# A change to a kernel

A Trainium2 kernel in Tile for eight cores. Each change is traced through the code before it is run; then its result is given, and at the end why.

## The inputs

From the reference program:

~~~python
D_MODEL = 1024
BATCH = 1
SEQ = 512
DEPTH = 2
N_A_LAYERS = DEPTH // 2
N_B_LAYERS = DEPTH - N_A_LAYERS
GDN_HEADS = 8
GDN_DK = 128
GDN_DV = 128
GDN_QK_WIDTH = GDN_HEADS * GDN_DK
GDN_V_WIDTH = GDN_HEADS * GDN_DV
GDN_CONV = 4
GDN_CHUNK = 64
GDN_IN_WIDTH = 2 * GDN_QK_WIDTH + 2 * GDN_V_WIDTH + 2 * GDN_HEADS
FOX_HEADS = 16
FOX_HD = 64
FOX_WIDTH = FOX_HEADS * FOX_HD
FOX_QBLOCK = 128
KV_WIDTH = 2 * FOX_WIDTH + FOX_HEADS
D_FF = int(math.ceil(8 * D_MODEL / 3 / 256) * 256)
RMS_EPS = 1e-6
kernel_name = "yoco_gdn_fox_hybrid"
_drawn_inputs = setup_float32
def setup_float32(seed: int = 0) -> dict:
    key = jax.random.key(0)
    ks = jax.random.split(key, 20)
    f32 = jnp.float32
    def w(k, shape, fan_in):
        return jax.random.normal(k, shape, f32) * (fan_in ** -0.5)
    def gain(k, shape):
        return 1.0 + 0.1 * jax.random.normal(k, shape, f32)
    x = jax.random.normal(ks[0], (BATCH, SEQ, D_MODEL), f32)
    a_init = jax.random.uniform(ks[9], (N_A_LAYERS, GDN_HEADS), f32, 1.0, 16.0)
    dt = jnp.exp(jax.random.uniform(ks[10], (N_A_LAYERS, GDN_HEADS), f32, math.log(1e-3), math.log(0.1)))
    return {
        "x": x,
        "pre_mix_norm": gain(ks[1], (DEPTH, D_MODEL)),
        "post_mix_norm": gain(ks[2], (DEPTH, D_MODEL)),
        "pre_ffn_norm": gain(ks[3], (DEPTH, D_MODEL)),
        "post_ffn_norm": gain(ks[4], (DEPTH, D_MODEL)),
        "w_ffn_in": w(ks[5], (DEPTH, D_MODEL, 2 * D_FF), D_MODEL),
        "w_ffn_out": w(ks[6], (DEPTH, D_FF, D_MODEL), D_FF),
        "gdn_w_in": w(ks[7], (N_A_LAYERS, D_MODEL, GDN_IN_WIDTH), D_MODEL),
        "gdn_conv": w(ks[8], (N_A_LAYERS, GDN_CONV, 2 * GDN_QK_WIDTH + GDN_V_WIDTH), GDN_CONV),
        "gdn_a_log": jnp.log(a_init),
        "gdn_dt_bias": dt + jnp.log(-jnp.expm1(-dt)),
        "gdn_out_norm": gain(ks[11], (N_A_LAYERS, GDN_DV)),
        "gdn_w_out": w(ks[12], (N_A_LAYERS, GDN_V_WIDTH, D_MODEL), GDN_V_WIDTH),
        "kv_norm": gain(ks[13], (D_MODEL,)),
        "w_kv": w(ks[14], (D_MODEL, KV_WIDTH), D_MODEL),
        "b_forget": 2.0 + 0.5 * jax.random.normal(ks[15], (FOX_HEADS,), f32),
        "fox_w_q": w(ks[16], (N_B_LAYERS, D_MODEL, FOX_WIDTH), D_MODEL),
        "fox_w_o": w(ks[17], (N_B_LAYERS, FOX_WIDTH, D_MODEL), FOX_WIDTH),
    }
def setup_float32(seed=0):
    import zlib
    import numpy as np
    out = dict(_drawn_inputs(seed))
    spreads = {}
    factors = {}
    for name, (base, spread) in spreads.items():
        noise = np.random.default_rng([zlib.crc32(name.encode()), seed]).standard_normal(out[name].shape)
        drawn = base * np.exp(spread * noise) if base else spread * noise
        out[name] = __import__('jax').numpy.asarray(drawn.astype(out[name].dtype))
    for name, factor in factors.items():
        out[name] = (out[name] * factor).astype(out[name].dtype)
    return out
def setup_inputs():
    return {k: jnp.asarray(v).astype(jnp.bfloat16) for k, v in setup_float32(0).items()}
~~~

## The kernel

This version passes the check below. Parts that the changes do not touch are left out, as marked.

~~~python
import math
import ml_dtypes
import numpy as np
import concourse.bass as bass
from concourse import mybir
CORES = [list(range(8))]
ALU = mybir.AluOpType
DepClass = mybir.DependencyClass
ACTF = mybir.ActivationFunctionType
AX = mybir.AxisListType.X
BF = mybir.dt.bfloat16
F32 = mybir.dt.float32
EPS = 1e-6
NEG = -1e30
LEVELS = [1, 2, 4, 8, 16, 32, 64]
# ... lines 16 to 24 left out
def _constants():
# ... lines 26 to 28 left out
    for s in LEVELS:
# ... lines 30 to 34 left out
def kernel(tc, ins, outs):
    nc = tc.nc
    out = outs[0]
    PE, V, S, G, Q = nc.tensor, nc.vector, nc.scalar, nc.gpsimd, nc.sync
# ... lines 39 to 42 left out
    with tc.sbuf_pool(name="sb", bufs=1) as pool, tc.sbuf_pool(name="wk", bufs=2) as work, tc.sbuf_pool(name="one", bufs=1) as one, tc.psum_pool(name="pa", bufs=4) as pa, tc.psum_pool(name="pb", bufs=4) as pb:
        def sb(name, shape, dt=BF):
            return pool.tile(shape, dt, name=name)
        def wk(tag, shape, dt=BF):
            return work.tile(shape, dt, name=tag, tag=tag)
        turn = [0]
        def bank(which=None, bf=False):
            if which is None:
                which = turn[0]
                turn[0] ^= 1
            shape, dt = ([128, 1024], BF) if bf else ([128, 512], F32)
            return (pb.tile(shape, dt, name="psb", tag="psb") if which else pa.tile(shape, dt, name="psa", tag="psa"))
        def bankb(which=None):
            return bank(which, True)
        xs = wk("hg", [128, 4, 1024])
        for b in range(4):
            Q.dma_start(out=xs[:, b, :], in_=ins["x"][0][b * 128:(b + 1) * 128])
        identt = sb("identt", [128, 128])
        S.dma_start(out=identt[:], in_=id_d[:, :])
        ident = identt[:]
        rows = sb("rows", [128, 128])
        S.dma_start(out=rows[0:16], in_=ins["pre_mix_norm"][:, :].rearrange("l (k p) -> (l k) p", p=128))
        pid = Q.partition_id()
        win = ins["gdn_w_in"][0].rearrange("(k p) c -> p k c", p=128)
        wqkvz = sb("wqkvz", [128, 8, 512])
        def load_w(j):
            Q.dma_start(out=wqkvz[:, :, j * 128:(j + 1) * 128], in_=win[:, :, bass.ds(pid * 128 + j * 1024, 128)])
# ... lines 70 to 73 left out
        gsc = sb("gsc", [128, 2])
        Q.dma_start(out=gsc[:, 0:1], in_=ins["gdn_a_log"][:, :].partition_broadcast(128).rearrange("q a b -> q (a b)"))
        Q.dma_start(out=gsc[:, 1:2], in_=ins["gdn_dt_bias"][:, :].partition_broadcast(128).rearrange("q a b -> q (a b)"))
# ... lines 77 to 83 left out
        maskB = cb[:, 128:256]
        lmask = [cb[:, 256 + 64 * i:320 + 64 * i] for i in range(7)]
        o1 = 256 + 64 * 7
        m1t = cb[:, o1:o1 + 64]
        trib = cb[:, o1 + 64:o1 + 192]
        for j in (0, 2, 3):
            load_w(j)
        for i, nm in enumerate(["post_mix_norm", "pre_ffn_norm", "post_ffn_norm"]):
            Q.dma_start(out=rows[16 * i + 16:16 * i + 32], in_=ins[nm][:, :].rearrange("l (k p) -> (l k) p", p=128))
        Q.dma_start(out=rows[64:72], in_=ins["kv_norm"][:].rearrange("(k p) -> k p", p=128))
# ... lines 94 to 120 left out
        wo = one.tile([128, 8, 1024], BF, name="wo", tag="wo")
        Q.dma_start(out=wo[:], in_=ins["fox_w_o"][0].rearrange("(k p) c -> p k c", p=128))
        def order(after, before, cls=DepClass.NoSync):
            tc.add_manual_dep(after.ins, before.ins.name, mybir.DependencyInfo(cls, mybir.DependencyReason.DATA), reason="order")
        acts, tables = [], []
        def act(*a, **kw):
            i = S.activation(*a, **kw)
            if tables:
                order(i, tables[-1])
            acts.append(i)
            return i
        def table(name):
            t = S.preload_act_table_set(name)
            for i in acts:
                order(t, i)
            if tables:
                order(t, tables[-1])
            acts.clear()
            tables.append(t)
        LNEXP, SILU = "natural_log_exp_and_others", "silu_and_others"
        table(LNEXP)
        epst = sb("epst", [128, 2], F32)
        V.memset(epst[:, 0:1], EPS)
        V.memset(epst[:, 1:2], math.log(128.0 ** -0.5))
        eps = epst[:, 0:1]
        onesb_t = sb("onesb", [128, 128])
        V.memset(onesb_t[:], 1.0)
        onesb = onesb_t[:]
        onesf_t = sb("onesf", [128, 128], F32)
        V.memset(onesf_t[:], 1.0)
        onesf = onesf_t[:]
        cpad = sb("cpad", [128, 3, 515])
        V.memset(cpad[:, :, 0:3], 0.0)
        normf = sb("normf", [128, 72], F32)
        def nbc(i):
            return normf[:, i * 8:i * 8 + 8].unsqueeze(2).to_broadcast([128, 8, 64])
        PRE_MIX, POST_MIX, PRE_FFN, POST_FFN, KVN = 0, 2, 4, 6, 8
        def v3(t):
            return t[:].rearrange("p (k t) -> p k t", k=8)
        def ch(i):
            return slice(i * 128, (i + 1) * 128)
        def all_gather(dst, src, pattern="R p k t -> S p k (R t)"):
            with tc.collective(replica_groups=CORES, shared_outs=[dst], sems=1) as cc:
                (s,) = cc.sems
                inc = cc.remote_dma_broadcast_einops(dst, src, remote_sem=s, repeat=pattern)
                cc.wait_inc(s, inc, acquire=[dst])
        def all_to_all(dst, src):
            with tc.collective(replica_groups=CORES, shared_outs=[dst], sems=1) as cc:
                (s,) = cc.sems
                inc = cc.remote_dma_broadcast_einops(dst, src, remote_sem=s, rearrange="R p S f -> S p R f")
                cc.wait_inc(s, inc, acquire=[dst])
        def rstd_of(src, tag):
            sq = wk("sq", [128, 512])
            act(sq[:], src, ACTF.Square)
            ss = bank()
            for k in range(8):
                PE.matmul(ss[:, 0:64], onesb, sq[:, k * 64:(k + 1) * 64], start=(k == 0), stop=(k == 7))
            rs = wk("rs", [128, 64], F32)
            act(rs[:], ss[:, 0:64], ACTF.Ln, bias=eps, scale=1.0 / 1024)
            act(rs[:], rs[:], ACTF.Exp, scale=-0.5)
            return rs
        def residual(xin, fps, wi, name):
            fw = wk("fw", [128, 512], F32)
            V.tensor_tensor(v3(fw), v3(fps), nbc(wi), ALU.mult)
            rs = rstd_of(fps[:], name)
            V.tensor_tensor(v3(fw), v3(fw), rs[:].unsqueeze(1).to_broadcast([128, 8, 64]), ALU.mult)
            xo = sb(name, [128, 512], F32)
            V.tensor_tensor(xo[:], fw[:], xin[:], ALU.add)
            return xo
        def normed(xin, wi, name):
            h = sb(name, [128, 512])
            rs = rstd_of(xin[:], name)
            if wi is None:
                V.tensor_tensor(v3(h), v3(xin), rs[:].unsqueeze(1).to_broadcast([128, 8, 64]), ALU.mult)
            else:
                xw = wk("xw", [128, 512], F32)
                V.tensor_tensor(v3(xw), v3(xin), nbc(wi), ALU.mult)
                V.tensor_tensor(v3(h), v3(xw), rs[:].unsqueeze(1).to_broadcast([128, 8, 64]), ALU.mult)
            return h
        def gathered(h, name):
# ... lines 201 to 335 stand in the diff
        U = sb("U", [128, 512])
# ... lines 337 to 447 stand in the diff
                if i == 0:
# ... lines 449 to 483 stand in the diff
        bff = sb("bff", [128, 2], F32)
        V.tensor_copy(bff[:], bfg[:])
        xtp = bankb(1)
        for k in range(8):
            PE.transpose(xtp[:, k * 64:(k + 1) * 64], xq[:, ch(k)], ident[0:64, 0:64])
        x0 = sb("x0", [128, 512], F32)
        V.tensor_copy(x0[:], xtp[:, 0:512])
        def out_proj(o_, w_, name):
            oall = sb(name, [128, 8, 64])
            all_to_all(oall[:], v3(o_))
            p_ = bank()
            for c in range(8):
                for h in range(8):
                    PE.matmul(p_[:, c * 64:(c + 1) * 64], w_[:, h, c * 128:(c + 1) * 128], oall[:, h, :], start=(h == 0), stop=(h == 7))
            return p_
        def ffn(l, xin, wpre, wpost, name):
            h = normed(xin, wpre, "h" + name)
            hT = gathered(h, "hg" + name)
            ac = one.tile([128, 3, 512], BF, name="act", tag="act")
            table(SILU)
            for m, (f0, fn) in enumerate(FT):
                gp, up_ = bank(), bank()
                for p_, off in ((gp, 0), (up_, 352)):
                    for k in range(8):
                        PE.matmul(p_[0:fn, :], wgu[l][:, k, off + f0:off + f0 + fn], hT[:, k, :], start=(k == 0), stop=(k == 7))
                sg = wk("sg", [128, 512])
                act(sg[0:fn], gp[0:fn, :], ACTF.Silu)
                V.tensor_tensor(ac[0:fn, m, :], sg[0:fn], up_[0:fn, :], ALU.mult)
            table(LNEXP)
            fp = bank()
            for pc in range(4):
                fs = one.tile([128, 8, 128], BF, name="fs%d" % pc, tag="fs%d" % pc)
                fr = one.tile([128, 8, 128], BF, name="fr%d" % pc, tag="fr%d" % pc)
                for c2 in range(2):
                    c = pc * 2 + c2
                    p_ = bank()
                    for m, (f0, fn) in enumerate(FT):
                        PE.matmul(p_[:], w2[l][0:fn, m, c * 128:(c + 1) * 128], ac[0:fn, m, :], start=(m == 0), stop=(m == 2))
                    (V.tensor_copy if c2 == 0 else S.copy)(fs[:, :, c2 * 64:(c2 + 1) * 64], tok3(p_[:]))
                all_to_all(fr[:], fs[:])
                for r in range(8):
                    PE.matmul(fp[:, pc * 128:(pc + 1) * 128], ident, fr[:, r, :], start=(r == 0), stop=(r == 7))
            return residual(xin, fp, wpost, "x" + name)
        mixA = out_proj(og, wout, "oallA")
        x1 = residual(x0, mixA, POST_MIX, "x1")
        x2 = ffn(0, x1, PRE_FFN, POST_FFN, "A")
        for k in range(8):
            V.tensor_scalar(wk_[:, k, :], wk_[:, k, :], normf[:, 64 + k:65 + k], None, ALU.mult)
            V.tensor_scalar(wv_[:, k, :], wv_[:, k, :], normf[:, 64 + k:65 + k], None, ALU.mult)
            V.tensor_scalar(wf_[:, k, :], wf_[:, k, :], normf[:, 64 + k:65 + k], None, ALU.mult)
            V.tensor_scalar(wq_[:, k, :], wq_[:, k, :], normf[:, 8 + k:9 + k], None, ALU.mult)
        ka = [sb("ka%d" % h, [128, 512]) for h in range(2)]
        qa = [sb("qa%d" % h, [128, 512]) for h in range(2)]
        for h in range(2):
            G.memset(ka[h][:], 0.0)
            G.memset(qa[h][:], 1.0)
        xh = normed(x2, None, "xh")
        hB = gathered(xh, "hB")
        fps = bank()
        for j in range(4):
            for k in range(8):
                PE.matmul(fps[:, 2 * j:2 * j + 2], hB[:, k, j * 128:(j + 1) * 128], wf_[:, k, :], start=(k == 0), stop=(k == 7))
        fl = sb("fl", [128, 4, 8], F32)
        fv, fa, ff = [fl[:, i, :].rearrange("p (j h) -> p j h", h=2) for i in range(3)]
        V.tensor_tensor(fv, fps[:, 0:8].rearrange("p (j h) -> p j h", h=2), bff[:].unsqueeze(1).to_broadcast([128, 4, 2]), ALU.add)
        act(fl[:, 1, :], fl[:, 0, :], ACTF.Abs)
        act(fl[:, 1, :], fl[:, 1, :], ACTF.Exp, scale=-1.0)
        act(fl[:, 1, :], fl[:, 1, :], ACTF.Ln, bias=1.0)
        V.scalar_tensor_tensor(fl[:, 2, :], fl[:, 0, :], 0.0, fl[:, 1, :], ALU.min, ALU.subtract)
        cps = bank()
        for j in range(4):
            PE.matmul(cps[:, 2 * j:2 * j + 2], tri, ff[:, j, :], start=True, stop=(j == 0))
            for jj in range(j):
                PE.matmul(cps[:, 2 * j:2 * j + 2], onesf, ff[:, jj, :], start=False, stop=(jj == j - 1))
        nck = sb("nck", [128, 8], F32)
        V.tensor_scalar(nck[:], cps[:, 0:8], -1.0, None, ALU.mult)
        spl = sb("spl", [128, 8, 3])
        rem = sb("rem", [128, 8], F32)
        V.tensor_copy(spl[:, :, 0], nck[:])
        V.tensor_tensor(rem[:], nck[:], spl[:, :, 0], ALU.subtract)
        V.tensor_copy(spl[:, :, 1], rem[:])
        V.tensor_tensor(rem[:], rem[:], spl[:, :, 1], ALU.subtract)
        V.tensor_copy(spl[:, :, 2], rem[:])
        augp = bank()
        for h in range(2):
            a0 = 64 - 64 * h
            for j in range(4):
                PE.matmul(augp[a0:a0 + 3, ch(j)], spl[:, 2 * j + h, :], ident, start=True, stop=True)
            V.tensor_copy(ka[h][a0:a0 + 3, :], augp[a0:a0 + 3, :])
        kp, qp2 = bank(), bank()
# ... lines 574 to 577 left out
        for h in range(2):
            hs = slice(64 * h, 64 * h + 64)
            V.tensor_copy(ka[h][hs, :], kp[hs, :])
            act(qa[h][hs, :], qp2[hs, :], ACTF.Copy, scale=0.125)
        vp = bank()
        for j in range(4):
            for k in range(8):
                PE.matmul(vp[:, ch(j)], hB[:, k, j * 128:(j + 1) * 128], wv_[:, k, :], start=(k == 0), stop=(k == 7))
# ... lines 586 to 589 left out
        for i in range(4):
            for h in range(2):
                n = 128 * (i + 1)
                sp = bank()
                PE.matmul(sp[:, 0:n], qa[h][:, ch(i)], ka[h][:, 0:n], start=True, stop=False)
                PE.matmul(sp[:, ch(i)], ident, maskA, start=False, stop=True)
                V.tensor_reduce(mx[:, 2 * i + h:2 * i + h + 1], sp[:, 0:n], AX, ALU.max)
                V.tensor_scalar(Dm[:, h, ch(i)], ident, mx[:, 2 * i + h:2 * i + h + 1], -1.0, ALU.mult, ALU.mult)
        pT = [[sb("pT%d%d" % (h, j), [128, 512 - 128 * j]) for j in range(4)] for h in range(2)]
        for j in range(4):
            for h in range(2):
                n = 512 - 128 * j
                tp = bank()
                PE.matmul(tp[:, 0:n], ka[h][:, ch(j)], qa[h][:, 128 * j:512], start=True, stop=False)
                PE.matmul(tp[:, 0:n], onesb, Dm[:, h, 128 * j:512], start=False, stop=False)
                PE.matmul(tp[:, 0:128], ident, maskB, start=False, stop=True)
                act(pT[h][j][:], tp[:, 0:n], ACTF.Exp)
        po, psu = bank(), bank()
        for h in range(2):
            hs = slice(64 * h, 64 * h + 64)
            for j in range(4):
                PE.matmul(po[hs, 128 * j:512], va[:, j, hs], pT[h][j][:], start=(j == 0), stop=(j == 3))
            for j in range(4):
                PE.matmul(psu[hs, 128 * j:512], onesb[:, 0:64], pT[h][j][:], start=(j == 0), stop=(j == 3))
        lns = wk("lnr", [128, 512], F32)
        act(lns[:], psu[:], ACTF.Ln)
        rns = wk("lnr", [128, 512], F32)
        act(rns[:], lns[:], ACTF.Exp, scale=-1.0)
        of = sb("of", [128, 512])
        V.tensor_tensor(of[:], po[:], rns[:], ALU.mult)
# ... lines 620 to 624 left out
        xo = bankb()
        for k in range(8):
            a0 = 64 * (k // 4)
            PE.transpose(xo[a0:a0 + 64, (k % 4) * 128:(k % 4) * 128 + 128], xb[:, k * 64:(k + 1) * 64], ident)
        fo = sb("fo", [128, 512])
        V.tensor_copy(fo[:], xo[:, 0:512])
        fa_ = wk("hg", [128, 8, 512])
        all_gather(fa_[:], fo[:], "R p f -> S p R f")
        for hf in range(2):
            Q.dma_start(out=out[0].rearrange("(r t) d -> t r d", r=8)[:, :, hf * 512:(hf + 1) * 512], in_=fa_[64 * hf:64 * hf + 64, :, :])
~~~

## The check

Each version is built for the chip and then run in the instruction-level simulator with its race detector on. The run must end, and the outputs must be finite and agree with the reference within bounds. A version can fail by a data race, a semaphore race, a deadlock, NaN or inf, wrong values, a read of memory that it has not written, or a refusal by the build. The simulator fills memory that was never written with NaN and refuses most reads of bytes that still belong to an earlier tile. Tile gives a tile its slot at its first write; tiles of one tag take their slots in the order in which the code first writes them, while other ready work may be reordered; a deadlock over slots is found when the kernel is built.

## Change 1, to the kernel above

~~~diff
--- before.py
+++ after.py
@@ -201,135 +201,176 @@
             t = wk("hg", [128, 8, 512])
             all_gather(t[:], v3(h))
             return t
+        def tok3(ap):
+            return ap.rearrange("p (r t) -> p r t", r=8)
+        def half(t, s, which):
+            return t.rearrange("p (n two s) -> p n two s", two=2, s=s)[:, :, which, :]
+        def ns(ap, s):
+            return ap.rearrange("p (n s) -> p n s", s=s)
+        def bc128(c):
+            return c.to_broadcast([128, 128])
+        def colb(c):
+            return c.unsqueeze(2).to_broadcast([128, 4, 128])
         zz = sb("zz", [128, 512])
         V.memset(zz[:], 0.0)
+        Ws = [[sb("W%d_%d" % (i, j), [128, 256]) for i in range(1, 7)] for j in range(2)]
+        for i in range(6):
+            for j in range(2):
+                G.memset(Ws[j][i][:], 0.0)
         def warm(n):
             for _ in range(n):
                 w_ = bank(1)
                 PE.matmul(w_[:], zz[:, 0:128], zz[:], start=True, stop=True)
-        warm(12)
-        nps = bankb(1)
-        PE.transpose(nps[:, 0:16], rows[0:16, :], ident[0:16, 0:16])
-        V.tensor_copy(normf[:, 0:16], nps[:, 0:16])
-        ssx = sb("ssx", [128, 4, 4], F32)
+        manual = tc.manual_schedule(engines={mybir.EngineType.PE, mybir.EngineType.Activation, mybir.EngineType.DVE})
+        manual.__enter__()
         junk = [one.tile([128, 512], BF, name="junk%d" % i, tag="junk%d" % i) for i in range(2)]
         hA = wk("hg", [128, 8, 512])
-        for hf in range(2):
-            tps = [bankb(0) for _ in range(2)]
+        ssx = sb("ssx", [128, 4, 4], F32)
+        identft = sb("identf", [128, 128], F32)
+        identf = identft[:]
+        V.tensor_copy(identf, ident)
+        T = [sb("T%d" % i, [128, 256]) for i in range(2)]
+        X = [sb("X%d" % i, [128, 256]) for i in range(2)]
+        def stats(b):
+            act(junk[0][:], xs[:, b, 0:512], ACTF.Square, accum_out=ssx[:, 0, b:b + 1])
+            V.tensor_tensor_reduce(junk[1][:], xs[:, b, 512:1024], xs[:, b, 512:1024], 1.0, 0.0, ALU.mult, ALU.add, ssx[:, 1, b:b + 1])
+        def xpose(hf, tps):
             for b in (2 * hf, 2 * hf + 1):
-                sa, sv, rr = [ssx[:, i, b:b + 1] for i in range(3)]
-                act(junk[0][:], xs[:, b, 0:512], ACTF.Square, accum_out=sa)
-                V.tensor_tensor_reduce(junk[1][:], xs[:, b, 512:1024], xs[:, b, 512:1024], 1.0, 0.0, ALU.mult, ALU.add, sv)
-                V.tensor_scalar(sv, sv, 1.0 / 1024, EPS, ALU.mult, ALU.add)
-                act(rr, sa, ACTF.Ln, bias=sv, scale=1.0 / 1024)
-                act(rr, rr, ACTF.Exp, scale=-0.5)
-                V.tensor_scalar(xs[:, b, :], xs[:, b, :], rr, None, ALU.mult)
                 for k in range(8):
                     c0 = (k % 4) * 256 + (b % 2) * 128
                     PE.transpose(tps[k // 4][:, c0:c0 + 128], xs[:, b, ch(k)], ident)
-            for k in range(8):
+        def evac(hf, tps):
+            for k in (0, 4, 1, 5, 2, 6, 3, 7):
                 src = tps[k // 4][:, (k % 4) * 256:(k % 4) * 256 + 256]
                 dst = hA[:, k, hf * 256:hf * 256 + 256]
                 if k < 4:
                     V.tensor_scalar(dst, src, normf[:, k:k + 1], None, ALU.mult)
                 else:
                     act(dst, src, ACTF.Copy, scale=normf[:, k:k + 1])
-        def tok3(ap):
-            return ap.rearrange("p (r t) -> p r t", r=8)
+        warm(5)
+        nps = bankb(1)
+        PE.transpose(nps[:, 0:16], rows[0:16, :], ident[0:16, 0:16])
+        stats(0)
+        V.tensor_copy(normf[:, 0:16], nps[:, 0:16])
+        tps0 = [bankb(0) for _ in range(2)]
+        xpose(0, tps0)
+        evac(0, tps0)
+        tps1 = [bankb(0) for _ in range(2)]
+        xpose(1, tps1)
+        stats(1)
+        evac(1, tps1)
+        stats(2)
+        stats(3)
+        rr = ssx[:, 2, :]
+        V.tensor_tensor(rr, ssx[:, 0, :], ssx[:, 1, :], ALU.add)
+        act(rr, rr, ACTF.Ln, bias=eps, scale=1.0 / 1024)
+        act(rr, rr, ACTF.Exp, scale=-0.5)
+        def proj(j, which):
+            p_ = bank(which)
+            def mms(ks):
+                for k in ks:
+                    PE.matmul(p_[:], wqkvz[:, k, ch(j)], hA[:, k, :], start=(k == 0), stop=(k == 7))
+            return p_, mms
+        kproj, kmm = proj(1, 0)
+        kmm(range(8))
         cps_ = bankb(1)
         PE.transpose(cps_[:, 0:13], rowc[0:13, :], ident[0:13, 0:13])
         ctf = sb("ctf", [128, 13], F32)
         V.tensor_copy(ctf[:], cps_[:, 0:13])
         onf = ctf[:, 12:13]
+        cdiag = sb("cdiag", [128, 12, 128])
+        for j in (4, 5, 6, 7):
+            V.tensor_scalar(cdiag[:, j, :], ident, ctf[:, j:j + 1], None, ALU.mult)
+        for j in (0, 1, 2, 3, 8, 9, 10, 11):
+            G.tensor_scalar(cdiag[:, j, :], ident, ctf[:, j:j + 1], None, ALU.mult)
+        rsp = bank(0)
+        for i in range(4):
+            PE.matmul(rsp[:, ch(i)], bc128(rr[:, i:i + 1]), identf, start=True, stop=True)
+        rsb = sb("rsb", [128, 512], F32)
+        act(rsb[:], rsp[:], ACTF.Copy)
         ba = bank(1)
         for j in range(4):
             for k in range(8):
                 PE.matmul(ba[:, 2 * j:2 * j + 2], hA[:, k, ch(j)], wba[:, k, :], start=(k == 0), stop=(k == 7))
-        def proj(j):
-            p_ = bank(j != 1)
-            for k in range(8):
-                PE.matmul(p_[:], wqkvz[:, k, ch(j)], hA[:, k, :], start=(k == 0), stop=(k == 7))
-            return p_
-        kproj = proj(1)
-        cdiag = sb("cdiag", [128, 12, 128])
-        for j in (4, 5, 6, 7, 0, 1, 2, 3, 8, 9, 10, 11):
-            (V if j // 4 == 1 else G).tensor_scalar(cdiag[:, j, :], ident, ctf[:, j:j + 1], None, ALU.mult)
+        gsf = sb("gsf", [128, 4], F32)
+        V.tensor_copy(gsf[:, 0:2], gsc[:])
+        act(gsf[:, 2:3], gsf[:, 0:1], ACTF.Exp)
+        nega, dtb = gsf[:, 2:3], gsf[:, 1:2]
+        bav = ba[:, 0:8].rearrange("p (j c) -> p c j", c=2)
+        sm = sb("sm", [128, 18, 4], F32)
+        vv = sm[:, 0:2, :]
+        sp2 = sm[:, 2:4, :]
+        spb, spa = sm[:, 2, :], sm[:, 3, :]
+        g, lnb, beta, nG, eG, ekd, egl, be, Gc, Gb = [sm[:, i, :] for i in range(6, 16)]
+        V.tensor_tensor(vv, bav, rr.unsqueeze(1).to_broadcast([128, 2, 4]), ALU.mult)
+        V.tensor_scalar(vv[:, 0, :], vv[:, 0, :], -1.0, None, ALU.mult)
+        V.tensor_scalar(vv[:, 1, :], vv[:, 1, :], dtb, None, ALU.add)
+        act(sp2, vv, ACTF.Abs)
+        act(sp2, sp2, ACTF.Exp, scale=-1.0)
+        act(sp2, sp2, ACTF.Ln, bias=1.0)
+        V.tensor_tensor(cpad[:, 1, 3:515], kproj[:], rsb[:], ALU.mult)
         trif = sb("trif", [128, 128], F32)
-        G.tensor_copy(trif[:], trib)
+        V.tensor_copy(trif[:], trib)
         tri = trif[:]
-        identft = sb("identf", [128, 128], F32)
-        G.tensor_copy(identft[:], ident)
-        identf = identft[:]
+        V.scalar_tensor_tensor(sp2, vv, 0.0, sp2, ALU.max, ALU.add)
+        V.tensor_scalar(g, spa, nega, -1.0, ALU.mult, ALU.mult)
+        V.tensor_scalar(lnb, spb, -1.0, None, ALU.mult)
+        qproj, qmm = proj(0, 1)
+        qmm(range(3))
         def conv(j, which):
             p_ = bank(which)
             for i in range(4):
                 PE.matmul(p_[:], cdiag[:, 4 * j + i, :], cpad[:, j, i:i + 512], start=(i == 0), stop=(i == 3))
             return p_
-        def sigm(src, name):
-            e = wk("sg_e", [128, 512], F32)
-            act(e[:], src, ACTF.Exp, scale=-1.0)
-            act(e[:], e[:], ACTF.Ln, bias=1.0)
-            sg = wk("sg_s", [128, 512])
-            act(sg[:], e[:], ACTF.Exp, scale=-1.0)
-            return sg
-        def conv_silu(j, p_, which, halves=1):
-            V.tensor_copy(cpad[:, j, 3:515], p_[:])
-            c_ps = conv(j, which)
-            sg = sigm(c_ps[:], "sg%d" % j)
-            c_ = sb("cv%d" % j, [128, 512])
-            V.tensor_tensor(c_[:], c_ps[:], sg[:], ALU.mult)
-            return c_
-        def l2n(c_, j, which):
-            sq = wk("sq", [128, 512])
-            V.tensor_tensor(sq[:], c_[:], c_[:], ALU.mult)
-            p_ = bank(which)
-            PE.matmul(p_[:], onesb, sq[:], start=True, stop=True)
-            lnr = wk("lnr", [128, 512], F32)
-            act(lnr[:], p_[:], ACTF.Ln, bias=eps)
-            rn = wk("rn", [128, 512])
-            if j == 0:
-                act(rn[:], lnr[:], ACTF.Exp, scale=-0.5, bias=epst[:, 1:2])
-            else:
-                act(rn[:], lnr[:], ACTF.Exp, scale=-0.5)
-            t = sb("qk%d" % j, [128, 512])
-            V.tensor_tensor(t[:], c_[:], rn[:], ALU.mult)
-            return t
-        ck = conv_silu(1, kproj, 0)
-        gsf = sb("gsf", [128, 4], F32)
-        V.tensor_copy(gsf[:, 0:2], gsc[:])
-        act(gsf[:, 2:3], gsf[:, 0:1], ACTF.Exp)
-        V.tensor_scalar(gsf[:, 2:3], gsf[:, 2:3], -1.0, None, ALU.mult)
-        nega, dtb = gsf[:, 2:3], gsf[:, 1:2]
-        bav = ba[:, 0:8].rearrange("p (j c) -> p c j", c=2)
-        sm = sb("sm", [128, 16, 4], F32)
-        vv = sm[:, 0:2, :]
-        sp2 = sm[:, 2:4, :]
-        y2 = sm[:, 4:6, :]
-        spb, spa = sm[:, 2, :], sm[:, 3, :]
-        g, lnb, beta, nG, eG, ekd, egl, be = [sm[:, i, :] for i in range(6, 14)]
-        V.tensor_scalar(vv[:, 0, :], bav[:, 0, :], -1.0, None, ALU.mult)
-        V.tensor_scalar(vv[:, 1, :], bav[:, 1, :], dtb, None, ALU.add)
-        act(sp2, vv, ACTF.Abs)
-        act(sp2, sp2, ACTF.Exp, scale=-1.0)
-        act(sp2, sp2, ACTF.Ln, bias=1.0)
-        V.scalar_tensor_tensor(sp2, vv, 0.0, sp2, ALU.max, ALU.add)
-        V.tensor_scalar(g, spa, nega, None, ALU.mult)
-        V.tensor_scalar(lnb, spb, -1.0, None, ALU.mult)
+        sg_ = {}
+        def sig1(src, n):
+            sg_[n] = (wk("sg_e", [128, 512], F32), wk("sg_s", [128, 512]))
+            act(sg_[n][0][:], src, ACTF.Exp, scale=-1.0)
+        def sig2(n):
+            act(sg_[n][0][:], sg_[n][0][:], ACTF.Ln, bias=1.0)
+        def sig3(n):
+            act(sg_[n][1][:], sg_[n][0][:], ACTF.Exp, scale=-1.0)
+            return sg_[n][1]
+        convk = conv(1, 0)
         gps = bank(1)
         PE.matmul(gps[:, 0:4], tri, g, start=True, stop=True)
         PE.matmul(gps[:, 4:8], onesf, g, start=True, stop=True)
+        V.tensor_tensor(Gb, gps[:, 0:4], lnb, ALU.add)
         V.tensor_scalar(nG, gps[:, 0:4], -1.0, None, ALU.mult)
-        def bc128(c):
-            return c.to_broadcast([128, 128])
+        V.tensor_copy(Gc, gps[:, 0:4])
+        V.tensor_tensor(ekd, gps[:, 4:8], nG, ALU.add)
+        qmm(range(3, 5))
+        sig1(convk[:], "k")
+        sig2("k")
         growb = bank(0)
         for i in range(4):
-            PE.matmul(growb[:, ch(i)], bc128(g[:, i:i + 1]), tri, start=True, stop=False)
-            PE.matmul(growb[:, ch(i)], bc128(lnb[:, i:i + 1]), identf, start=False, stop=False)
+            PE.matmul(growb[:, ch(i)], bc128(Gb[:, i:i + 1]), identf, start=True, stop=False)
             PE.matmul(growb[:, ch(i)], ident, maskB, start=False, stop=True)
+        sgk = sig3("k")
+        ck = sb("cv1", [128, 512])
+        V.tensor_tensor(ck[:], convk[:], sgk[:], ALU.mult)
+        sqk = wk("sq", [128, 512])
+        V.tensor_tensor(sqk[:], ck[:], ck[:], ALU.mult)
+        qmm(range(5, 8))
         decTb = sb("decTb", [128, 512])
         for i in range(4):
             act(decTb[:, ch(i)], growb[:, ch(i)], ACTF.Exp, bias=nG[:, i:i + 1])
-        kT = l2n(ck, 1, 0)
+        vproj, vmm = proj(2, 1)
+        vmm(range(0, 4))
+        V.tensor_tensor(cpad[:, 0, 3:515], qproj[:], rsb[:], ALU.mult)
+        for i in range(2):
+            for t in (T, X):
+                V.tensor_copy(t[i][:].rearrange("p (i c) -> p i c", i=2), ident.unsqueeze(1).to_broadcast([128, 2, 128]))
+        kn = bank(0)
+        PE.matmul(kn[:], onesb, sqk[:], start=True, stop=True)
+        vmm(range(4, 8))
+        lnr = wk("lnr", [128, 512], F32)
+        act(lnr[:], kn[:], ACTF.Ln, bias=eps)
+        rnk = wk("rn", [128, 512])
+        act(rnk[:], lnr[:], ACTF.Exp, scale=-0.5)
+        kT = sb("kT", [128, 512])
+        V.tensor_tensor(kT[:], ck[:], rnk[:], ALU.mult)
+        convq = conv(0, 1)
         kkp = bank(0)
         for i in range(4):
             PE.matmul(kkp[:, ch(i)], kT[:, ch(i)], kT[:, ch(i)], start=True, stop=True)
@@ -337,111 +378,171 @@
         for g2 in range(2):
             gs = slice(256 * g2, 256 * g2 + 256)
             V.tensor_tensor(U[:, gs], kkp[:, gs], decTb[:, gs], ALU.mult)
-        T = [sb("T%d" % i, [128, 256]) for i in range(2)]
-        X = [sb("X%d" % i, [128, 256]) for i in range(2)]
-        Ws = [[sb("W%d_%d" % (i, j), [128, 256]) for i in range(1, 7)] for j in range(2)]
-        for i in range(2):
-            for t in (T, X):
-                V.tensor_copy(t[i][:].rearrange("p (i c) -> p i c", i=2), ident.unsqueeze(1).to_broadcast([128, 2, 128]))
-        for i in range(6):
-            for j in range(2):
-                G.memset(Ws[j][i][:], 0.0)
-        def half(t, s, which):
-            return t.rearrange("p (n two s) -> p n two s", two=2, s=s)[:, :, which, :]
-        def ns(ap, s):
-            return ap.rearrange("p (n s) -> p n s", s=s)
-        for li, s in enumerate(LEVELS):
-            for j in range(2):
-                Tj, Xj = T[j], X[j]
-                wp = bank(0)
+        V.tensor_tensor(cpad[:, 2, 3:515], vproj[:], rsb[:], ALU.mult)
+        wps = {}
+        def stepA_pe(li, j):
+            s = LEVELS[li]
+            wp = wps[j] = bank(0)
+            for i in range(2):
+                r_ = half(ident if s == 1 else T[j][:, ch(i)], s, 0)
+                PE.matmul(ns(wp[:, i * 64:(i + 1) * 64], s), U[:, ch(2 * j + i)], r_, start=True, stop=True)
+        def stepA_dve(li, j):
+            s = LEVELS[li]
+            wp = wps[j]
+            if s == 1:
+                w1 = wk("w1", [128, 128])
+                V.tensor_tensor(w1[:].rearrange("p (i c) -> p i c", i=2), wp[:, 0:128].rearrange("p (i c) -> p i c", i=2),
+                                lmask[0].unsqueeze(1).to_broadcast([128, 2, 64]), ALU.mult)
+                V.tensor_tensor(half(T[j][:], 1, 0), half(T[j][:], 1, 0), w1[:].unsqueeze(2), ALU.add)
+                return
+            V.tensor_tensor(half(Ws[j][li - 1][:], s, 0).rearrange("p (i n) s -> p i n s", i=2), wp[:, 0:128].rearrange("p (i n s) -> p i n s", i=2, s=s),
+                            ns(lmask[li], s).unsqueeze(1).to_broadcast([128, 2, 64 // s, s]), ALU.mult)
+        def stepX1(j):
+            x1 = wk("x1", [128, 128])
+            V.tensor_tensor(x1[:].rearrange("p (i c) -> p i c", i=2), half(U[:, 256 * j:256 * j + 256], 1, 1).rearrange("p (i n) o -> p i (n o)", i=2),
+                            m1t.unsqueeze(1).to_broadcast([128, 2, 64]), ALU.mult)
+            V.tensor_tensor(half(X[j][:], 1, 1), half(X[j][:], 1, 1), x1[:].unsqueeze(2), ALU.add)
+        def stepB(li, j):
+            s = LEVELS[li]
+            W, Xj = Ws[j][li - 1], X[j]
+            if s != 64:
+                ut = bank(0)
                 for i in range(2):
-                    r_ = half(ident if s == 1 else Tj[:, ch(i)], s, 0)
-                    PE.matmul(ns(wp[:, i * 64:(i + 1) * 64], s), U[:, ch(2 * j + i)], r_, start=True, stop=True)
-                if s == 1:
-                    w1 = wk("w1", [128, 128])
-                    V.tensor_tensor(w1[:].rearrange("p (i c) -> p i c", i=2), wp[:, 0:128].rearrange("p (i c) -> p i c", i=2),
-                                    lmask[0].unsqueeze(1).to_broadcast([128, 2, 64]), ALU.mult)
-                    V.tensor_tensor(half(Tj[:], 1, 0), half(Tj[:], 1, 0), w1[:].unsqueeze(2), ALU.add)
-                    x1 = wk("x1", [128, 128])
-                    V.tensor_tensor(x1[:].rearrange("p (i c) -> p i c", i=2), half(U[:, 256 * j:256 * j + 256], 1, 1).rearrange("p (i n) o -> p i (n o)", i=2),
-                                    m1t.unsqueeze(1).to_broadcast([128, 2, 64]), ALU.mult)
-                    V.tensor_tensor(half(Xj[:], 1, 1), half(Xj[:], 1, 1), x1[:].unsqueeze(2), ALU.add)
-                    continue
-                W = Ws[j][li - 1]
-                V.tensor_tensor(half(W[:], s, 0).rearrange("p (i n) s -> p i n s", i=2), wp[:, 0:128].rearrange("p (i n s) -> p i n s", i=2, s=s),
-                                ns(lmask[li], s).unsqueeze(1).to_broadcast([128, 2, 64 // s, s]), ALU.mult)
-                if s != 64:
-                    ut = bank(0)
-                    for i in range(2):
-                        PE.matmul(ns(ut[:, i * 64:(i + 1) * 64], s), Xj[:, ch(i)], half(W[:, ch(i)], s, 0), start=True, stop=True)
-                    V.tensor_tensor(half(Tj[:], s, 0), half(Tj[:], s, 0), ns(ut[:, 0:128], s), ALU.add)
-                ux = bank(0)
-                for i in range(2):
-                    PE.matmul(ns(ux[:, i * 64:(i + 1) * 64], s), W[:, ch(i)], half(Xj[:, ch(i)], s, 1), start=True, stop=False)
-                    PE.matmul(ns(ux[:, i * 64:(i + 1) * 64], s), ident, half(Xj[:, ch(i)], s, 1), start=False, stop=True)
-                act(half(Xj[:], s, 1), ns(ux[:, 0:128], s), ACTF.Copy)
-        act(eG, gps[:, 0:4], ACTF.Exp)
-        act(egl, gps[:, 4:8], ACTF.Exp)
-        act(beta, lnb, ACTF.Exp)
-        V.tensor_tensor(ekd, gps[:, 4:8], nG, ALU.add)
-        act(ekd, ekd, ACTF.Exp)
-        V.tensor_tensor(be, beta, eG, ALU.mult)
-        vproj = proj(2)
-        vT = conv_silu(2, vproj, 1)
-        qproj = proj(0)
-        cq = conv_silu(0, qproj, 1)
-        qT = l2n(cq, 0, 1)
-        grow2 = bank(1)
-        for i in range(4):
-            PE.matmul(grow2[:, ch(i)], bc128(g[:, i:i + 1]), tri, start=True, stop=False)
-            PE.matmul(grow2[:, ch(i)], ident, maskB, start=False, stop=True)
-        decT = sb("decT", [128, 512])
-        for i in range(4):
-            act(decT[:, ch(i)], grow2[:, ch(i)], ACTF.Exp, bias=nG[:, i:i + 1])
-        grow = bank(1)
-        for i in range(4):
-            PE.matmul(grow[:, ch(i)], bc128(g[:, i:i + 1]), tri, start=True, stop=True)
-        eGr = sb("eGr", [128, 512])
-        act(eGr[:], grow[:], ACTF.Exp)
-        qkp = bank(1)
-        for i in range(4):
-            PE.matmul(qkp[:, ch(i)], kT[:, ch(i)], qT[:, ch(i)], start=True, stop=True)
-        aqk = sb("aqk", [128, 512])
-        V.tensor_tensor(aqk[:], qkp[:], decT[:], ALU.mult)
-        qd = sb("qd", [128, 512])
-        G.tensor_tensor(qd[:], qT[:], eGr[:], ALU.mult)
-        ktp = bankb(1)
-        for i in range(4):
-            PE.transpose(ktp[:, ch(i)], kT[:, ch(i)], ident)
+                    PE.matmul(ns(ut[:, i * 64:(i + 1) * 64], s), Xj[:, ch(i)], half(W[:, ch(i)], s, 0), start=True, stop=True)
+                V.tensor_tensor(half(T[j][:], s, 0), half(T[j][:], s, 0), ns(ut[:, 0:128], s), ALU.add)
+            ux = bank(0)
+            for i in range(2):
+                PE.matmul(ns(ux[:, i * 64:(i + 1) * 64], s), W[:, ch(i)], half(Xj[:, ch(i)], s, 1), start=True, stop=False)
+                PE.matmul(ns(ux[:, i * 64:(i + 1) * 64], s), ident, half(Xj[:, ch(i)], s, 1), start=False, stop=True)
+            act(half(Xj[:], s, 1), ns(ux[:, 0:128], s), ACTF.Copy)
         rhs = sb("rhs", [128, 4, 256])
         kd = sb("kd", [128, 4, 128])
-        k3 = ktp[:, 0:512].rearrange("p (i d) -> p i d", i=4)
-        def colb(c):
-            return c.unsqueeze(2).to_broadcast([128, 4, 128])
-        V.tensor_tensor(rhs[:, :, 0:128], k3, colb(be), ALU.mult)
-        V.tensor_tensor(kd[:], k3, colb(ekd), ALU.mult)
-        vtp = bankb(1)
-        for i in range(4):
-            PE.transpose(vtp[:, ch(i)], vT[:, ch(i)], ident)
-        V.tensor_tensor(rhs[:, :, 128:256], vtp[:, 0:512].rearrange("p (i d) -> p i d", i=4), colb(beta), ALU.mult)
-        zproj = proj(3)
-        sgz = sigm(zproj[:], "sgz")
+        decT = sb("decT", [128, 512])
+        eGr = sb("eGr", [128, 512])
+        zs = sb("zs", [128, 512])
         gz = sb("gz", [128, 512])
-        V.scalar_tensor_tensor(gz[:], zproj[:], onf, sgz[:], ALU.mult, ALU.mult)
+        cq = sb("cv0", [128, 512])
+        vT = sb("cv2", [128, 512])
+        qT = sb("qT", [128, 512])
+        qd = sb("qd", [128, 512])
+        aqk = sb("aqk", [128, 512])
+        h = {}
+        def f_smalls():
+            act(eG, gps[:, 0:4], ACTF.Exp)
+            act(egl, gps[:, 4:8], ACTF.Exp)
+            act(beta, lnb, ACTF.Exp)
+            act(ekd, ekd, ACTF.Exp)
+            act(be, Gb, ACTF.Exp)
+        def f_grow2():
+            grow2 = bank(1)
+            for i in range(4):
+                PE.matmul(grow2[:, ch(i)], bc128(Gc[:, i:i + 1]), identf, start=True, stop=True)
+            act(eGr[:], grow2[:], ACTF.Exp)
+            G.tensor_tensor(qd[:], qT[:], eGr[:], ALU.mult)
+        def f_grow2m():
+            h["g3"] = bank(1)
+            for i in range(4):
+                PE.matmul(h["g3"][:, ch(i)], bc128(Gc[:, i:i + 1]), identf, start=True, stop=False)
+                PE.matmul(h["g3"][:, ch(i)], ident, maskB, start=False, stop=True)
+        def f_dec():
+            for i in range(4):
+                act(decT[:, ch(i)], h["g3"][:, ch(i)], ACTF.Exp, bias=nG[:, i:i + 1])
+        def f_qmul():
+            V.tensor_tensor(cq[:], convq[:], sg_["q"][1][:], ALU.mult)
+            h["sqq"] = wk("sq", [128, 512])
+            V.tensor_tensor(h["sqq"][:], cq[:], cq[:], ALU.mult)
+        def f_qn():
+            h["qn"] = bank(1)
+            PE.matmul(h["qn"][:], onesb, h["sqq"][:], start=True, stop=True)
+        def f_qln():
+            h["lnq"] = wk("lnr", [128, 512], F32)
+            act(h["lnq"][:], h["qn"][:], ACTF.Ln, bias=eps)
+        def f_qex():
+            h["rnq"] = wk("rn", [128, 512])
+            act(h["rnq"][:], h["lnq"][:], ACTF.Exp, scale=-0.5, bias=epst[:, 1:2])
+        def f_qT():
+            V.tensor_tensor(qT[:], cq[:], h["rnq"][:], ALU.mult)
+        def f_qk():
+            h["qk"] = bank(1)
+            for i in range(4):
+                PE.matmul(h["qk"][:, ch(i)], kT[:, ch(i)], qT[:, ch(i)], start=True, stop=True)
+        def f_aqk():
+            V.tensor_tensor(aqk[:], h["qk"][:], decT[:], ALU.mult)
+        def f_ktp():
+            h["ktp"] = bankb(1)
+            for i in range(4):
+                PE.transpose(h["ktp"][:, ch(i)], kT[:, ch(i)], ident)
+        def k3():
+            return h["ktp"][:, 0:512].rearrange("p (i d) -> p i d", i=4)
+        def f_rhsk():
+            V.tensor_tensor(rhs[:, :, 0:128], k3(), colb(be), ALU.mult)
+        def f_kd():
+            V.tensor_tensor(kd[:], k3(), colb(ekd), ALU.mult)
+        def f_cv():
+            h["cv"] = conv(2, 1)
+        def f_vmul():
+            V.tensor_tensor(vT[:], h["cv"][:], sg_["v"][1][:], ALU.mult)
+        def f_vtp():
+            h["vtp"] = bankb(1)
+            for i in range(4):
+                PE.transpose(h["vtp"][:, ch(i)], vT[:, ch(i)], ident)
+        def f_rhsv():
+            V.tensor_tensor(rhs[:, :, 128:256], h["vtp"][:, 0:512].rearrange("p (i d) -> p i d", i=4), colb(beta), ALU.mult)
+        def f_z(a, b):
+            def f():
+                if a == 0:
+                    h["z"] = proj(3, 1)
+                h["z"][1](range(a, b))
+            return f
+        def f_zs():
+            V.tensor_tensor(zs[:], h["z"][0][:], rsb[:], ALU.mult)
+        def f_gz():
+            G.tensor_tensor(gz[:], zs[:], sg_["z"][1][:], ALU.mult)
+        fill = [
+            [lambda: sig1(convq[:], "q"), f_ktp, f_smalls],
+            [lambda: sig2("q"), f_cv, f_rhsk],
+            [lambda: sig3("q")],
+            [f_qmul, f_grow2m, f_z(0, 2)],
+            [lambda: sig1(h["cv"][:], "v"), f_kd],
+            [f_qn, lambda: sig2("v"), f_z(2, 4)],
+            [f_qln, f_z(4, 6)],
+            [f_qex, f_z(6, 8)],
+            [f_qT, lambda: sig3("v"), f_grow2],
+            [f_dec, f_vmul],
+            [f_qk, f_vtp, f_zs],
+            [f_aqk],
+            [f_rhsv, lambda: sig1(zs[:], "z")],
+            [lambda: sig2("z"), lambda: sig3("z"), f_gz],
+        ]
+        fill = iter(fill)
+        def filler():
+            for f in next(fill, []):
+                f()
+        stepA_pe(0, 0)
+        stepA_pe(0, 1)
+        stepA_dve(0, 0)
+        stepX1(0)
+        filler()
+        stepA_pe(1, 0)
+        stepA_dve(0, 1)
+        stepX1(1)
+        for li in range(1, 7):
+            stepA_dve(li, 0)
+            stepA_pe(li, 1)
+            filler()
+            stepB(li, 0)
+            stepA_dve(li, 1)
+            if li < 6:
+                stepA_pe(li + 1, 0)
+            filler()
+            stepB(li, 1)
+        filler()
         wu = sb("wu", [128, 4, 256])
         MT = sb("MT", [128, 2, 128])
         qe = sb("qe", [128, 512])
         og = sb("og", [128, 512])
         St = [None] * 3
-        def state(i):
-            sp = bank(0)
-            PE.matmul(sp[:, 0:128], kd[:, i, :], wu[:, i, 128:256], start=True, stop=(i == 0))
-            if i > 0:
-                PE.matmul(sp[:, 0:128], MT[:, i - 1, :], St[i - 1][:], start=False, stop=True)
-            s_ = sb("St%d" % i, [128, 128])
-            V.tensor_copy(s_[:], sp[:, 0:128])
-            St[i] = s_
-        for j in range(2):
+        def wu_of(j):
             for i in range(2):
                 p_ = bank(0)
                 PE.matmul(p_[:, 0:256], X[j][:, ch(i)], rhs[:, 2 * j + i, :], start=True, stop=True)
@@ -449,35 +550,58 @@
                     V.tensor_copy(wu[:, 2 * j + i, :], p_[:, 0:256])
                 else:
                     act(wu[:, 2 * j + i, :], p_[:, 0:256], ACTF.Copy)
-            if j == 0:
-                state(0)
+        def state(i):
+            sp = bank(1)
+            PE.matmul(sp[:, 0:128], kd[:, i, :], wu[:, i, 128:256], start=True, stop=(i == 0))
+            if i > 0:
+                PE.matmul(sp[:, 0:128], MT[:, i - 1, :], St[i - 1][:], start=False, stop=True)
+            s_ = sb("St%d" % i, [128, 128])
+            V.tensor_copy(s_[:], sp[:, 0:128])
+            St[i] = s_
+        def mt(j):
             c = 1 + j
             mp = bank(0)
             PE.matmul(mp[:, 0:128], wu[:, c, 0:128], kd[:, c, :], start=True, stop=True)
             V.scalar_tensor_tensor(MT[:, j, :], ident, egl[:, c:c + 1], mp[:, 0:128], ALU.mult, ALU.subtract)
-            state(c)
+        def qeff(lo, hi):
             qp = bank(0)
-            lo = 128 if j == 0 else 256
-            for i in ((1,) if j == 0 else (2, 3)):
+            for i in range(lo, hi):
                 PE.matmul(qp[:, ch(i)], wu[:, i, 0:128], aqk[:, ch(i)], start=True, stop=True)
-            V.tensor_tensor(qe[:, lo:256 * j + 256], qd[:, lo:256 * j + 256], qp[:, lo:256 * j + 256], ALU.subtract)
-            op = bank(0)
+            V.tensor_tensor(qe[:, 128 * lo:128 * hi], qd[:, 128 * lo:128 * hi], qp[:, 128 * lo:128 * hi], ALU.subtract)
+        def outs_a(j):
+            op = bank(1)
             for i in range(2 * j, 2 * j + 2):
                 o_ = slice((i - 2 * j) * 128, (i - 2 * j) * 128 + 128)
                 PE.matmul(op[:, o_], wu[:, i, 128:256], aqk[:, ch(i)], start=True, stop=(i == 0))
                 if i > 0:
                     PE.matmul(op[:, o_], St[i - 1][:], qe[:, ch(i)], start=False, stop=True)
-            gs = slice(256 * j, 256 * j + 256)
             sqo = wk("sqo", [128, 256])
             act(sqo[:], op[:, 0:256], ACTF.Square)
+            return op, sqo
+        def outs_b(j, op, sqo):
+            gs = slice(256 * j, 256 * j + 256)
             ssp = bank(1)
             PE.matmul(ssp[:, 0:256], onesb, sqo[:], start=True, stop=True)
             om = wk("om", [128, 256])
-            V.tensor_tensor(om[:], op[:, 0:256], gz[:, gs], ALU.mult)
+            V.scalar_tensor_tensor(om[:], op[:, 0:256], onf, gz[:, gs], ALU.mult, ALU.mult)
             lno = wk("lno", [128, 256], F32)
             act(lno[:], ssp[:, 0:256], ACTF.Ln, bias=eps, scale=1.0 / 128)
             act(lno[:], lno[:], ACTF.Exp, scale=-0.5)
             V.tensor_tensor(og[:, gs], om[:], lno[:], ALU.mult)
+        wu_of(0)
+        wu_of(1)
+        state(0)
+        mt(0)
+        mt(1)
+        state(1)
+        qeff(1, 2)
+        qeff(2, 4)
+        state(2)
+        oa = outs_a(0)
+        ob = outs_a(1)
+        outs_b(0, *oa)
+        outs_b(1, *ob)
+        manual.__exit__(None, None, None)
         nps2 = bankb(1)
         PE.transpose(nps2[:, 0:72], rows[0:72, :], ident[0:72, 0:72])
         V.tensor_copy(normf[:, 16:72], nps2[:, 16:72])
~~~

### Trace

1. Hunks in order.
 - Hunk 1a: helpers move up. `Ws` is allocated and zeroed earlier on GpSimd. `tc.manual_schedule` is opened over PE, Activation and DVE.
 - Hunk 1b: `xs` is no longer scaled. `hA` takes raw x times gain, and `rr` becomes `ssx[:, 2, :]`. New `rsb` and `identf` are made; `trif` moves to DVE.
 - Hunk 1c: `sm` grows to 18 rows with `Gc` and `Gb`. `growb` is rebuilt from `Gb`, the projections are scaled by `rsb`, and `sigm` is split into `sig1/2/3`.
 - Hunk 2: the level loop is split into `stepA_pe`, `stepA_dve`, `stepX1` and `stepB`, with 14 `fill` groups. `zs` is new and `gz` moves to GpSimd.
 - Hunk 3: the tail is regrouped into `wu_of`, `state`, `mt`, `qeff`, `outs_a` and `outs_b`, and the manual region closes.

2. Normalisation. Is the token order of `rsb` right? `stats(b)` fills `ssx[:, 0, b]` from columns 0:512 and `ssx[:, 1, b]` from 512:1024, for b = 0 to 3, all before `V.tensor_tensor(rr, ...)`. All 8 columns are therefore written. The matmul `bc128(rr[:, i:i + 1])` against `identf` gives out[m, n] = sum over k of rr[k]·I[k, n] = rr[n] on every row. Column i*128+n is token i*128+n. `xpose` places block b at `hf*256 + (b%2)*128`, which is b*128: b=0 at 0, b=2 at 256, b=3 at 384. They match. `identf` is written by DVE before use, and `eps` was set earlier.

3. Are all four projections and `ba` rescaled exactly once? k: `cpad[:, 1, 3:515]`, `kproj` times `rsb`. q: `cpad[:, 0]`. v: `cpad[:, 2]`. z: `zs`. `ba`: `bav` times `rr.unsqueeze(1)`, shape [128, 2, 4], with tokens on partitions and block j last. Each occurs once. Each operation takes one PSUM input, and the other is in SBUF, which satisfies the one-PSUM-input rule that the Trainium skill's PSUM page gives for VectorE.

4. Signs of the gates. `nega` now holds +exp(a_log), since the old multiply by -1 is gone. `V.tensor_scalar(g, spa, nega, -1.0, ALU.mult, ALU.mult)` restores the sign. `lnb` = -spb as before. `Gb` = gps[0:4] + lnb, and its matmul with `identf` gives Gb[n], the old tri sum plus lnb. `be` = exp(Gb) = beta·eG. `ekd` is summed by DVE and exponentiated in `f_smalls`; its reader `f_kd` comes in group 4. Unpacked names cover rows 6 to 15, ten names for `range(6, 16)`. `onf` leaves `gz` and returns in `om` as the per-partition scalar. The algebra agrees.

5. With engines in program order, can `pa` (4 slots) deadlock? That requires a first write whose slot is freed only by something later in the code. Order: tps0 ×2, tps1 ×2, kproj, rsp, convk, growb, kn, kkp, wp. kproj takes a tps0 slot after `evac(0)`, which precedes it. convk and growb follow `evac(1)`. At kn, kproj has been read by the `cpad[:, 1]` multiply and rsp by `rsb`. At kkp, convk was read by `sig1` and `ck`, and growb by `decTb`. In the loop at most two wp tiles plus ut or ux are live. No slot waits on later code.

6. The same for `pb`, where lives are longer.
 - Before the fills: qproj, gps, vproj and convq, at most four. qproj is released by the `cpad[:, 0]` multiply, written ahead of convq.
 - Group 0: ktp arrives with convq and gps live and vproj already read, so three.
 - Group 1: cv comes after `f_smalls` frees gps, so convq, ktp, cv.
 - Group 3: `f_qmul` frees convq; then ktp, cv, g3 and z make four.
 - Group 4: `f_kd` frees ktp.
 - Group 5: cv, g3, z, qn: four. `f_qln` in group 6 frees qn.
 - Group 8: cv, g3, z, grow2: four.
 - Group 9 frees g3 and cv.
 - Group 10: z, qk, vtp.
 
 The peak is exactly four, and each release stands before the next first write.

7. Do all fillers run? Calls: one before the loop, 2 per trip for li = 1 to 6 (12), one after: 14. `fill` has 14 lists, so `gz` in the last one is issued before `outs_b` reads it.

8. Work tags with two buffers. `sg_e`: k ends at `sig3("k")`, q spans groups 0–2, v 4–8, z 12–13. `sg_s`: q is written in group 2 and read in 3; v is written in group 8 and read in 9. `sq`, `lnr` and `rn` each have a k tile finished before the q tile. Closed.

9. Level loop by hand. li=0: `stepA_pe(0, 0)` and `(0, 1)` fill `wps[0]` and `wps[1]`. `stepA_dve(0, 0)` updates T[0], then `stepA_pe(1, 0)` overwrites `wps[0]`, already consumed. `stepA_dve(0, 1)` still sees the old `wps[1]`. li=1: `stepA_pe(1, 1)` follows T[1]'s update. li=3: `stepA_pe(4, 0)` comes after `stepB(3, 0)` updates T[0]. li=6: s=64 skips ut, no next A. `stepB` reads X before rewriting it. Same recurrence as the removed loop.

10. Split accumulation groups: `qmm(range(3))`, 3–5 and 5–8, with convk, gps and growb between, v in two pieces with kn between, and z in four pieces. Does a foreign start clear their bits? The Trainium skill's PSUM page confines the clear to the written bank. Each tile here owns a bank, and k runs 0 to 7 with start only at 0. It holds.

11. Reads by fillers. `f_rhsk` (group 1) needs `be` (group 0). `f_qT` needs `rnq` (group 7). `f_grow2` reads qT after `f_qT`. `f_aqk` needs decT (group 9). `f_rhsv` needs beta. The GpSimd operands `qT`, `eGr`, `zs`, `sg_["z"][1]` and `cdiag`'s `ident` and `ctf` are all in SBUF, so the PSUM ban is respected.

12. Tail. `state(1)` needs MT[0] from `mt(0)`; `state(2)` needs MT[1]. `outs_a(1)` reads St[1], St[2] and qe columns 256:512, written by `qeff(2, 4)`; i=1 uses `qeff(1, 2)`. Block 0 of qe is unwritten, but `if i > 0` skips it. PSUM: op0, op1 and ssp fit in four. `h` is rebound by later loops only after the last lambda ran.

13. Space: `rsb` adds 2 KiB and `zs` 1 KiB; growth is small. The loads of `rowc` and `wba` and the definition of `wba` are in left-out lines, and unchanged reads depend on them.

14. Weighing: the riskiest new access is the first write of grow2 in group 8 with cv, g3 and z already held in `pb`. It closes because `f_qln` in group 6 has released qn. No fault has been found on any printed path; the forecast is that the version passes.

Verdict before the run: it passes the check (chance of passing: 87 in 100).

### Result

The version passed the check.

## Why change 1 passed

A near version read memory that it had not written, or went out of bounds:

~~~text
concourse.bass_interp.WorkerFailure: Worker process crashed during simulation: 1 (exit code 1), 2 (exit code 1), 3 (exit code 1), 4 (exit code 1), 5 (exit code 1), 6 (exit code 1), 7 (exit code 1), 8 (exit code 1)
Worker 1 raised RuntimeError: Attempt to read data for sbuf tensor eGr_461 (id: 71) accessed memory that's uninitialized
(The other workers' errors are in this exception's `raised`, and on stderr.)
~~~

From that version to this one:

~~~diff
--- before.py
+++ after.py
@@ -416,5 +416,4 @@
                 PE.matmul(ns(ux[:, i * 64:(i + 1) * 64], s), ident, half(Xj[:, ch(i)], s, 1), start=False, stop=True)
             act(half(Xj[:], s, 1), ns(ux[:, 0:128], s), ACTF.Copy)
-        grow2 = bank(1)
         rhs = sb("rhs", [128, 4, 256])
         kd = sb("kd", [128, 4, 128])
@@ -436,7 +435,9 @@
             act(be, Gb, ACTF.Exp)
         def f_grow2():
+            grow2 = bank(1)
             for i in range(4):
                 PE.matmul(grow2[:, ch(i)], bc128(Gc[:, i:i + 1]), identf, start=True, stop=True)
             act(eGr[:], grow2[:], ACTF.Exp)
+            G.tensor_tensor(qd[:], qT[:], eGr[:], ALU.mult)
         def f_grow2m():
             h["g3"] = bank(1)
@@ -462,5 +463,4 @@
         def f_qT():
             V.tensor_tensor(qT[:], cq[:], h["rnq"][:], ALU.mult)
-            G.tensor_tensor(qd[:], qT[:], eGr[:], ALU.mult)
         def f_qk():
             h["qk"] = bank(1)
~~~

Group 8 of `fill` is `[f_qT, lambda: sig3("v"), f_grow2]`, and `eGr` is produced only by `act(eGr[:], grow2[:], ACTF.Exp)` inside `f_grow2`. The most breakable place is the only read of `eGr`, `G.tensor_tensor(qd[:], qT[:], eGr[:], ALU.mult)`.

In this version that line stands in `f_grow2` directly after the `act`. Both operands then have writers earlier in the code: `qT` from `f_qT`, `eGr` from the Exp. Tile tracks the accesses and makes the GpSimd multiply wait for both.

The near version had the multiply at the end of `f_qT`. The unchanged fill list calls `f_qT` before `f_grow2`, so the read of `eGr` was recorded with no earlier writer, and nothing made it wait. The message names tensor `eGr_461` as uninitialized. It does not name the instruction, but it can only be this multiply: no other printed line reads `eGr`, and every line left out after its allocation stands below the `act` that writes it. The other line that differs, `grow2 = bank(1)`, only moves the tile() call; the slot is given at the first write, so that move makes no fault.

The deciding rule comes from the check and the code: the simulator refuses such a read of bytes never written, and a wait exists only for a write that precedes the read in the code. In the kernel before the change, `act(eGr[:], grow[:], ACTF.Exp)` stood above the `qd` multiply, so it was safe there too.

On a chip. No chip run of this version is shown, and a pass in the simulator leaves that open.

The trace in hindsight. Correct forecast, but the point that the near version broke was only half checked. Step 11 closed the `qT` side ("`f_grow2` reads qT after `f_qT`") and put `eGr` in SBUF; it never named the `act` that writes `eGr` before the multiply. Step 14 picked the `pb` slot of grow2 as riskiest, not this read.

One detail of step 1 is false: `identf` is not new, since the removed lines already made it on GpSimd; the change makes it earlier and on DVE. Nothing later in the trace rests on that. The other steps hold. Recounted: 14 fill lists against 1 + 12 + 1 calls, ten names over `range(6, 16)`, and four live `pb` tiles in groups 3, 5 and 8.

The pass settles the slot order when the kernel is built, and in the simulator the regrouped level loop and the rescaled gates. Step 13 leaned on the left-out `rowc` and `wba` lines, as it said.

To carry over. When straight-line code is cut into closures run from a schedule list, check for each moved read, operand by operand, that the closure holding its writer is called earlier in the list, that the write stands above the read in the same closure, or that it stands in straight-line code that runs before the closure is called.
